# A change to a kernel

A Trainium2 kernel in raw Bass. Each change is traced through the code before it is run; then its result is given, and at the end why.

## The inputs

From the reference program:

~~~python
D_MODEL = 2048
BATCH = 1
SEQ = 256
DEPTH = 1
ATTN_WIDTH = D_MODEL // 2
HEAD_DIM_ATTN = 128
N_HEADS_ATTN = ATTN_WIDTH // HEAD_DIM_ATTN
DILATION_PATTERNS = ((128, 1), (512, 4), (2048, 16))
RET_WIDTH = D_MODEL // 2
N_HEADS_RET = 4
RET_V_DIM = RET_WIDTH // N_HEADS_RET
RET_QK_DIM = RET_V_DIM // 2
RET_CHUNK = 128
MIX_WIDTH = ATTN_WIDTH + RET_WIDTH
IN_SPLIT_SIZES = (ATTN_WIDTH, ATTN_WIDTH, ATTN_WIDTH, ATTN_WIDTH,
                  N_HEADS_RET * RET_QK_DIM, N_HEADS_RET * RET_QK_DIM, RET_WIDTH, RET_WIDTH)
IN_PROJ_WIDTH = sum(IN_SPLIT_SIZES)
IN_SPLIT_IDX = tuple(int(i) for i in np.cumsum(IN_SPLIT_SIZES)[:-1])
NORM_EPS = 1e-6
MASK_VALUE = -1e30
DEPTH_2 = 2
N_A = DEPTH_2 // 2
N_B = DEPTH_2 - N_A
A_QK_DIM = 128
A_V_DIM = 2 * A_QK_DIM
A_HEADS = D_MODEL // A_V_DIM
A_WIDTH = A_HEADS * A_V_DIM
B_HEAD_DIM = 128
B_HEADS = D_MODEL // B_HEAD_DIM
B_WIDTH = B_HEADS * B_HEAD_DIM
BLOCK = 128
NEG = -1e30
EPS = 1e-5
_drawn_inputs = setup_inputs
def setup_inputs(seed=0):
    out = dict(first_inputs(seed))
    for name, value in second_inputs(seed + 1).items():
        if name != "x":
            out[name + "_2"] = value
    return out
def setup_inputs(seed=0):
    import zlib
    import numpy as np
    out = dict(_drawn_inputs(seed))
    spreads = {}
    factors = {'norm_gain': 8.0,
     'b_ada': 3.62,
     'final_gain': 2.694,
     'b_mod_2': 5.839,
     'a_lam_k2_2': 8.0,
     'a_subln_g_2': 8.0,
     'kv_b_mod_2': 8.0}
    for name, (base, spread) in spreads.items():
        noise = np.random.default_rng([zlib.crc32(name.encode()), seed]).standard_normal(out[name].shape)
        drawn = base * np.exp(spread * noise) if base else spread * noise
        out[name] = __import__('jax').numpy.asarray(drawn.astype(out[name].dtype))
    for name, factor in factors.items():
        out[name] = (out[name] * factor).astype(out[name].dtype)
    return out
~~~

## The kernel

This version passes the check below. Parts that the changes do not touch are left out, as marked.

~~~python
import math
from contextlib import ExitStack
import numpy as np
import concourse.bass as bass
from concourse import mybir
F32 = mybir.dt.float32
F32R = mybir.dt.float32r
ALU = mybir.AluOpType
ACT = mybir.ActivationFunctionType
P = 128
D = 2048
SEQ = 256
TT = SEQ // P
KT = D // P
CHUNK = 512
STEP_KT = 2
STEPS = KT // STEP_KT
SLOTS = 8
LEAD = 4
GEMV_RING = 3
HEAD_RING = 5
TURN_BANKS = 4
TURNS = KT // 2
# ... lines 24 to 26 left out
FOX_HEADS = 16
HEAD = 128
WIDE = 256
QK_SCALE = HEAD ** -0.5
# ... lines 31 to 33 left out
NORM_EPS = 1e-6
EPS = 1e-5
LAM_INIT = 0.8 - 0.6 * math.exp(-0.3 * 0)
DN_ALPHA = (2.0 * 2) ** 0.25
(ADA_SHIFT, ADA_SCALE, ADA_GATE, A_SHIFT, A_SCALE, A_GATE, KV_SHIFT, KV_SCALE, B_SHIFT, B_SCALE,
# ... lines 39 to 45 stand in the diff
STEP_AT = {h: s for s, h in enumerate(STEP_HALVES)}
# ... lines 47 to 56 stand in the diff
SHORT = STEPS // 2
FIRST_PAIR = 2
HEAD_STEPS = 2 * HALF_KT
HEAD_TILES = 2 * KT
# ... lines 61 to 68 left out
VEC_FINAL = VEC_BIAS + MODS * KT
VEC_LN_G, VEC_LN_B = VEC_FINAL + KT, VEC_FINAL + 2 * KT
VECS = VEC_FINAL + 3 * KT
GATES = (ADA_GATE, A_GATE, B_GATE)
# ... lines 73 to 79 stand in the diff
        m, j = divmod(n - HEAD_STEPS, SHORT)
        return FIRST_ORDER[m], 0, m, j
# ... lines 82 to 112 left out
    for pair in range(PAIRS):
# ... lines 114 to 132 left out
def two_blocks(nc, a, out):
    UNITS = [DIL_HEADS + RET_HEADS, 2 * DIFF_HEADS, FOX_HEADS]
# ... lines 135 to 148 left out
        return 0 <= u < UNITS[layer] and not is_ret(layer, u) and (layer != 1 or u % 2 == 1)
    T = t_uses(UNITS, has_probs)
# ... lines 151 to 157 stand in the diff
        def sb(name, shape, dt=F32):
            return ctx.enter_context(nc.sbuf_tensor(name, shape, dt))
        def psum(name, shape):
            return ctx.enter_context(nc.psum_tensor(name, shape, F32))
        def sem(name):
            return ctx.enter_context(nc.semaphore(name))
# ... lines 164 to 169 stand in the diff
        with nc.sbuf_tensor("raw", [P, SLOTS, STEP_KT, CHUNK], F32) as raw:
            pass
        w_lo = sb("w_lo", [P, SLOTS, STEP_KT, CHUNK], F32R)
        gw = sb("gw", [P, GEMV_RING, D])
# ... lines 174 to 176 left out
        mod = sb("mod", [P, MODS, KT])
        scales = sb("scales", [P, 4, KT])
        kv_shift = sb("kv_shift", [P, KT])
        qk_t = sb("qk_t", [P, 2, 4 * P])
        probs = sb("probs", [P, 4 * 384])
        probs_t = sb("probs_t", [P, 2, 4 * P])
        bias = sb("bias", [P, 2, TT * SEQ])
        neg_max = sb("neg_max", [P, 4, TT])
        den = sb("den", [P, 4, TT])
        rden = sb("rden", [P, 4, TT])
        stats = sb("stats", [P, TT, 4, 6])
        moments = sb("moments", [P, TT, 2])
# ... lines 189 to 194 stand in the diff
        wf_hi = sb("wf_hi", [P, KT, FOX_HEADS], F32R)
        wf_lo = sb("wf_lo", [P, KT, FOX_HEADS], F32R)
        w_forget = probs[:, 512:512 + KT * FOX_HEADS].rearrange("p (k n) -> p k n", n=FOX_HEADS)
        ident = sb("ident", [P, P])
# ... lines 199 to 204 left out
        side = sb("side", [P, 2, CHUNK])
        banks = [psum(f"bank{i}", [P, CHUNK]) for i in range(8)]
        acc_banks, t_bank, s_banks, o_bank = banks[0:4], banks[4], banks[5:7], banks[7]
# ... lines 208 to 213 left out
        raw_landed = [sem(f"raw_landed{i}") for i in range(SLOTS)]
# ... lines 215 to 218 left out
        hi_ready = sem("hi_ready")
        lo_ready = sem("lo_ready")
        half_used = sem("half_used")
        parted = sem("parted")
        evacuated = sem("evacuated")
        gated = sem("gated")
        gate_stored = sem("gate_stored")
        gate_landed = sem("gate_landed")
        mod_ready = sem("mod_ready")
        tile_done = sem("tile_done")
# ... lines 229 to 236 left out
        summed = sem("summed")
        measured = sem("measured")
        gemv_used = sem("gemv_used")
        t_ready = sem("t_ready")
        t_free = sem("t_free")
        turned = sem("turned")
        turned_hi = sem("turned_hi")
        turned_lo = sem("turned_lo")
        shifted = sem("shifted")
# ... lines 246 to 257 left out
        scales_ready = sem("scales_ready")
# ... lines 259 to 266 left out
        normed = sem("normed")
        resid_ready = sem("resid_ready")
        var_ready = sem("var_ready")
        root_ready = sem("root_ready")
        squared = sem("squared")
# ... lines 272 to 277 stand in the diff
            eng.wait_ge(s, value)
        def decay_table(h):
            return area[:, K, h // 2, 1024 + (h % 2) * 512:1024 + (h % 2) * 512 + 512]
# ... lines 281 to 324 left out
        def turn_bank(m, r):
            return banks[4 + r % TURN_BANKS]
# ... lines 327 to 387 left out
        def _(pool):
# ... lines 389 to 406 left out
            def inverse_root(key):
                if key[0] == "head":
                    _, layer, u = key
                    n = HEAD_ROOTS[key]
                    pool.wait_ge(squared, TT * (n + 1))
                    nc.gpsimd.tensor_scalar(mean_sq[:], square_sums[:], 1.0 / WIDE, EPS if layer == 1 else NORM_EPS,
                                            ALU.mult, ALU.add).then_inc(meaned, 1)
                    pool.wait_ge(meaned, n + 1)
                elif key[0] == "x":
                    pool.wait_ge(consts_ready, 1)
                    pool.wait_ge(x_squared, TT)
# ... lines 418 to 431 stand in the diff
                for h in range(PAIR_STEPS):
                    for at, g in steps:
                        if h <= at < h + 1 and g + GEMV_RING < MODS * KT:
# ... lines 435 to 443 left out
            pool.wait_ge(raw_landed[1], 16)
# ... lines 445 to 453 left out
        def _(pe):
# ... lines 455 to 505 left out
            def turn_round(m, src, r):
                wait(pe, turned_lo, TURNS * (m - 1) + (r - TURN_BANKS + 1 if r >= TURN_BANKS else 0))
                bank = turn_bank(m, r)
                for k in range(2):
                    for tt in range(TT):
                        kt = 2 * r + k
                        last = nc.tensor.transpose(bank[:, k * SEQ + tt * P:k * SEQ + (tt + 1) * P],
                                                   src[:, tt, kt * P:(kt + 1) * P], ident[:])
                last.then_inc(turned, 1)
            def half(i, p0, c, j):
                if j == 0:
                    wait(pe, evacuated, i * 4 + (4 * p0 + 2 * c - 2))
                pe.wait_ge(lo_ready, i * 16 + (16 * p0 + STEPS * c + j + 1))
                products(c, j)
            def products(c, j):
                for k in range(STEP_KT):
# ... lines 522 to 537 stand in the diff
                    for j in range(STEPS - LEAD, STEPS):
                        if tt == 0:
                            pe.wait_ge(lo_ready, PAIR_STEPS * p + STEPS + j + 1)
                        for k in range(STEP_KT):
                            last = tile_products(1, j, k, tt)
                        if tt == TT - 1:
# ... lines 544 to 549 stand in the diff
                        for j in range(STEPS):
                            half(i, p0, c, j)
            def turn_and_pair(m, src, t_used):
                p = TURN_PAIR[m]
                pe.wait_ge(t_free, t_used)
                for r in range(TURN_BANKS):
                    turn_round(m, src, r)
                for c in range(2):
                    for j in range(STEPS):
                        if c == 0:
                            pe.wait_ge(turned_hi, TURNS * (m - 1) + j + 1)
                            pe.wait_ge(turned_lo, TURNS * (m - 1) + j + 1)
                        half(0, p, c, j)
                        if c == 0 and j < 2:
                            turn_round(m, src, TURN_BANKS + 2 * j)
                            turn_round(m, src, TURN_BANKS + 2 * j + 1)
# ... lines 566 to 677 left out
            for n in range(HEAD_STEPS, PAIR_STEPS * ATTENTION_PAIR[0]):
                short(n)
            attention_pair(4)
            attention_pair(5)
# ... lines 682 to 699 stand in the diff
            turn_and_pair(5, resid, T[("forget",)] + 1)
            attention_pair(24)
            attention_pair(25)
# ... lines 703 to 709 stand in the diff
            act.dma_start(ident[:], a["t_ident"]).then_inc(ident_landed, 16)
            def split_high(half, j, landed):
                b = j % LEAD
                act.wait_ge(raw_landed[j % SLOTS], landed)
                wait(act, half_used, half + (1 - LEAD))
                nc.scalar.copy(w_hi[:, b], raw[:, j % SLOTS]).then_inc(hi_ready, 1)
            def chunk_halves(i, scale, chunk, js):
                for j in js:
                    split_high(i * (STEPS * scale) + (STEPS * chunk + j), j,
                               i * (16 * scale) + 16 * (chunk + 1))
            def decay_powers(n):
                act.wait_ge(decay_ready, 1)
                act.wait_ge(head_lo, KT)
                wait(act, decay_used, n)
                nc.scalar.activation(side[:, 0], probs_t[:, 0], ACT.Exp, scale=decay[:, n:n + 1])
                nc.scalar.activation(side[:, 1], probs_t[:, 1], ACT.Exp,
                                     scale=decay[:, 4 + n:5 + n]).then_inc(decay_exped, 1)
            def keep(dst_of, scale):
                def copy_out(i, p0, c):
                    for tt in range(TT):
                        nc.scalar.activation(dst_of(i, p0, c, tt), acc_banks[2 * c + tt][:], ACT.Copy,
                                             scale=scale).then_inc(evacuated, 1)
                return copy_out
            def silu_gate(layer):
                def copy_out(i, p0, c):
                    for tt in range(TT):
# ... lines 736 to 741 stand in the diff
                    static = isinstance(i, int)
# ... lines 743 to 753 stand in the diff
                        log_sigmoid(1, TT * FOX_HEADS)
                    if copy_out and j == STEPS - 1:
                        act.wait_ge(half_used, i * 16 + (16 * p0 + h + 1))
                        copy_out(i, p0, c)
            def turn_plain(m):
                for r in range(TURNS):
                    act.wait_ge(turned, TURNS * (m - 1) + r + 1)
                    nc.scalar.copy(act_hi[:, 2 * r:2 * r + 2], banks[4 + r % TURN_BANKS][:].rearrange(
                        "p (k t) -> p k t", k=2)).then_inc(turned_hi, 1)
            def turn_scaled(m, n, shift):
                act.wait_ge(scales_ready, n)
                for r in range(TURNS):
                    turn_round(m, n, r, shift)
            def turn_round(m, n, r, shift):
                act.wait_ge(turned, TURNS * (m - 1) + r + 1)
                for k in range(2):
                    kt = 2 * r + k
                    last = nc.scalar.activation(act_hi[:, kt], turn_bank(m, r)[:, k * SEQ:(k + 1) * SEQ],
                                                ACT.Identity, scale=scales[:, n, kt:kt + 1],
                                                bias=shift[:, kt:kt + 1])
                last.then_inc(turned_hi, 1)
# ... lines 775 to 921 left out
            def keep_at(which, first, scale=1.0, col=0):
                return keep(lambda i, p0, c, tt: area[:, which, tt, bass.ds(
                    i * (2 * CHUNK) + (col + (2 * (p0 - first) + c) * CHUNK), CHUNK)], scale)
            def two_pairs(p0, copy_out):
                with act.Fori(0, 2) as i:
                    pair(i, p0, copy_out)
# ... lines 928 to 931 left out
            gate_rows_of(0)
            first_bias(1)
# ... lines 934 to 941 stand in the diff
            pair(0, 15, silu_gate(1))
            pair(0, 16, silu_gate(1))
            first_bias(2)
            turn_plain(3)
            gate_rows_of(1)
# ... lines 947 to 954 stand in the diff
            pair(0, 23, keep_at(Q, 23, QK_SCALE))
            pair(0, 24, keep_at(Q, 23, QK_SCALE))
# ... lines 957 to 964 left out
        def _(dve):
            chain = [0]
            def link(ins):
                chain[0] += 1
                ins.then_inc(dve_chain, 1)
                dve.wait_ge(dve_chain, chain[0])
            def chunk_halves(i, scale, chunk, js):
                for j in js:
# ... lines 973 to 978 stand in the diff
                nc.vector.tensor_tensor(w_lo[:, j % SLOTS], raw[:, j % SLOTS], w_hi[:, j % LEAD].bitcast(F32),
                                        ALU.subtract).then_inc(lo_ready, 1)
            def gemv_step(g):
# ... lines 982 to 985 left out
                nc.vector.tensor_tensor_reduce(out=w, in0=w, in1=c_act[:].rearrange("p (t n) -> p t n", t=TT),
                                               scale=1.0, scalar=0.0, op0=ALU.mult,
# ... lines 988 to 1080 left out
            def gate_y(layer):
                heads = ((4, 8, 10, 12), (2, 4, 6, 8), (4, 8, 12, 16))[layer]
                def take(i, p0, c):
                    p1 = p0 - GATE_PAIR[layer]
                    dve.wait_ge(finished, OUT0[layer] + heads[2 * p1 + c])
                    for tt in range(TT):
                        y = area[:, Q, tt, bass.ds(i * (2 * CHUNK) + (2 * p1 + c) * CHUNK, CHUNK)]
                        dve.wait_ge(evacuated, i * 4 + (4 * p0 + 2 * c + tt + 1))
                        nc.vector.tensor_tensor(y, y, side[:, tt], ALU.mult).then_inc(gated, 1)
                return take
            def add_out(layer):
                first = OUT_PAIR[layer]
                alpha = 1.0 if layer == 0 else DN_ALPHA
                def take(i, p0, c):
                    col = i * (2 * CHUNK) + (2 * (p0 - first) + c) * CHUNK
                    dve.wait_ge(half_used, i * 16 + (16 * p0 + STEPS * (c + 1)))
                    dve.wait_ge(gate_landed, 16 * (layer + 1))
                    for tt in range(TT):
                        nc.vector.tensor_tensor(side[:, tt], acc_banks[2 * c + tt][:], area[:, K, 0, bass.ds(col, CHUNK)],
                                                ALU.mult).then_inc(evacuated, 1)
                    for tt in range(TT):
                        x = resid[:, tt, bass.ds(col, CHUNK)]
# ... lines 1103 to 1108 stand in the diff
                                           resid[:, tt, bass.ds(col, CHUNK)]).then_inc(measured, 1)
                return take
            def last_out(i, p0, c):
                if c == 0:
                    add_out(2)(i, p0, c)
                    return
                gain, shift = row_places(2)
                half_row = [slice(n * D // 2, (n + 1) * D // 2) for n in range(2)]
# ... lines 1117 to 1123 stand in the diff
                                            ).then_inc(evacuated, 1)
                    dve.wait_ge(evacuated, 4 * p0 + 2 * c + tt + 1)
                    nc.vector.scalar_tensor_tensor(out=resid[:, tt, cols], in0=resid[:, tt, cols], scalar=DN_ALPHA,
# ... lines 1127 to 1133 stand in the diff
                    dve.wait_ge(rows_landed, 16 * 5)
                    for x in half_row:
# ... lines 1136 to 1142 stand in the diff
                                                       scalar=rstd[:, tt:tt + 1], in1=shift[:, x],
                                                       op0=ALU.mult, op1=ALU.add).then_inc(resid_ready, 1)
            def pair(p, take=None, last=False):
                gemv = gemv_steps(p)
                for h in range(PAIR_STEPS):
# ... lines 1148 to 1154 stand in the diff
                        if h <= at < h + 1:
                            gemv_step(g)
                            if g % KT == KT - 1:
                                finish_mod(g // KT)
                    if step:
                        values_step(*step)
                    if (p, h) == (FORGET_PAIR, FORGET_COPY):
                        dve.wait_ge(t_ready, T[("forget_rows",)] + 1)
                        for n, used in enumerate((forget_copied, t_free)):
                            cols = slice(n * P, (n + 1) * P)
# ... lines 1165 to 1168 left out
                    if (p, h) in NORM_ROW_AT:
                        norm_row(*NORM_ROW_AT[p, h])
# ... lines 1171 to 1176 stand in the diff
                    b = vecs[:, VEC_LN_B:VEC_LN_B + KT]
                    link(nc.vector.scalar_tensor_tensor(out=kv_shift[:], in0=mod[:, scale], scalar=1.0, in1=b,
                                                        op0=ALU.add, op1=ALU.mult))
                    link(nc.vector.tensor_tensor(kv_shift[:], kv_shift[:], shift, ALU.add))
                    shift = kv_shift[:]
                if gain is None:
                    nc.vector.tensor_scalar(scales[:, n], mod[:, scale], 1.0, None, ALU.add).then_inc(scales_ready, 1)
                else:
                    nc.vector.scalar_tensor_tensor(out=scales[:, n], in0=mod[:, scale], scalar=1.0,
# ... lines 1186 to 1193 stand in the diff
                    kt = 2 * r + k
                    nc.vector.tensor_scalar(side[:, r % 2, k * SEQ:(k + 1) * SEQ],
# ... lines 1196 to 1202 stand in the diff
                for r in range(TURNS):
                    dve.wait_ge(turned_hi, TURNS * (m - 1) + r + 1)
# ... lines 1205 to 1232 stand in the diff
                dve.wait_ge(rows_landed, 16 * (1, 3, 5)[layer])
                dve.wait_ge(normed, TT * layer + tt + 1)
                if layer == 0:
                    nc.vector.tensor_tensor(x, x, gain, ALU.mult).then_inc(resid_ready, 1)
                else:
                    link(nc.vector.tensor_tensor(x, x, gain, ALU.mult))
                    nc.vector.tensor_tensor(x, x, shift, ALU.add).then_inc(resid_ready, 1)
# ... lines 1240 to 1355 left out
            def make_lambda():
                for n in range(2):
                    nc.vector.tensor_tensor_reduce(
                        out=ls[:].rearrange("p a b -> p (a b)")[:, 0:HEAD], in0=probs[:, n * HEAD:(n + 1) * HEAD],
                        in1=probs[:, (2 + n) * HEAD:(3 + n) * HEAD], scale=1.0, scalar=0.0, op0=ALU.mult,
                        op1=ALU.add, accum_out=lam[:, n:n + 1]).then_inc(lam_products, 1)
# ... lines 1362 to 1366 left out
            def make_decay_table(h):
                dve.wait_ge(decay_exped, h + 1)
                nc.vector.tensor_tensor(decay_table(h), side[:, 0], side[:, 1], ALU.add).then_inc(decay_used, 1)
            head()
            front()
            pair(5, gate_y(0))
# ... lines 1373 to 1390 stand in the diff
            pair(23)
            pair(24)
# ... lines 1393 to 1399 left out
def weight_steps(inputs):
# ... lines 1401 to 1404 left out
    for n in range(HEAD_STEPS, FRONT_STEPS):
        q, kt0, _, j = short_of(n)
# ... lines 1407 to 1442 left out
~~~

## The check

Each version is built for the chip and then run in the instruction-level simulator with its race detector on. The run must end, and the outputs must be finite and agree with the reference within bounds. A version can fail by a data race, a semaphore race, a deadlock, NaN or inf, wrong values, a read of memory that it has not written, or a refusal by the build. The simulator fills memory that was never written with NaN and refuses most reads of bytes that still belong to an earlier tile.

## Change 1, to the kernel above

~~~diff
--- before.py
+++ after.py
@@ -39,7 +39,7 @@
  B_GATE) = range(11)
 MODS = 11
 PAIRS = 29
-PAIR_TILES = {2: 2, 3: 7, 4: 7, 5: 9, 6: 9, 7: 7, 8: 7, 9: 7, 10: 7, 11: 7, 12: 7, 13: 7, 14: 3, 15: 3, 16: 3, 17: 4,
+PAIR_TILES = {2: 2, 3: 7, 4: 7, 5: 9, 6: 10, 7: 8, 8: 5, 9: 7, 10: 7, 11: 7, 12: 7, 13: 7, 14: 3, 15: 3, 16: 3, 17: 4,
               18: 5, 19: 7, 20: 7, 21: 7, 22: 6, 23: 5, 24: 4, 25: 4, 26: 3}
 PAIR_STEPS = 2 * STEPS
 STEP_HALVES = (2, 5, 8, 11, 14, 17, 20, 23, 24, 26, 28, 30, 32, 34, 36, 38, 40, 42, 44, 46)
@@ -47,10 +47,15 @@
 ATTENTION_PAIR = (4, 14, 24)
 GATE_PAIR = (5, 15, 25)
 OUT_PAIR = (7, 17, 27)
+NORM_PAIR = (8, 18)
+TILE_ROUNDS = ((0, 0), (0, 1), (1, 0), (1, 1), (0, 2), (1, 2), (0, 3), (1, 3))
+BY_ACT = (1, 4)
+BY_DVE = (0, 2, 3, 5, 6, 7)
 TURN_PAIR = (0, 7, 9, 17, 19, 23, 27)
 FORGET_PAIR = 22
 FORGET_COPY, FORGET_TURN, FORGET_SIGMOID = 4, 6, 11
 NORM_ROW_AT = {(10, 3): (0, 0), (10, 10): (0, 1), (20, 3): (1, 0), (20, 10): (1, 1)}
+SQUARES_AT = {(7, 11): 0, (8, 3): 1, (8, 11): 2}
 DECAYS_AT, LAMBDA_AT, C_AT = (3, 1), (3, 4), (5, 1)
 DECAY_TABLE_AT = {(3, 6): 0, (3, 8): 1, (3, 10): 2, (3, 12): 3}
 HALF_KT = KT // 2
@@ -73,7 +78,7 @@
 def gemv_steps(pair):
     n = PAIR_TILES.get(pair, 0)
     first = HEAD_TILES + sum(k for p, k in PAIR_TILES.items() if p < pair)
-    begin, end = {2: (10, 16), 4: (1, 12), 5: (4, 16)}.get(pair, (1, 14))
+    begin, end = {2: (10, 16), 4: (1, 12), 5: (4, 16), 8: (1, 9), 18: (1, 9)}.get(pair, (1, 14))
     return [(begin + i * ((end - begin) / n), first + i) for i in range(n)]
 def short_of(n):
     if n < SECOND_AT:
@@ -151,7 +156,7 @@
     ROOTS = [("x",)]
     for layer in range(3):
         ROOTS += [("head", layer, u) for u in range(UNITS[layer]) if is_normed(layer, u)]
-        ROOTS.append(("norm", layer))
+        ROOTS += [("norm", layer, tt) for tt in range(TT)]
     HEAD_ROOTS = {key: n for n, key in enumerate(k for k in ROOTS if k[0] == "head")}
     ROOTS = {key: n for n, key in enumerate(ROOTS)}
     with ExitStack() as ctx:
@@ -164,6 +169,9 @@
         resid = sb("resid", [P, TT, D])
         act_hi = sb("act_hi", [P, KT, SEQ], F32R)
         act_lo = sb("act_lo", [P, KT, SEQ], F32R)
+        with nc.sbuf_tensor("q_and_k", [P, 2, TT, D], F32), \
+                nc.sbuf_tensor("early_hi", [P, LEAD, STEP_KT, CHUNK], F32R) as early_hi:
+            pass
         area = sb("area", [P, 3, TT, D])
         Q, K, V = 0, 1, 2
         w_hi = sb("w_hi", [P, LEAD, STEP_KT, CHUNK], F32R)
@@ -189,6 +197,8 @@
         mean_sq = sb("mean_sq", [P, TT])
         square_sums = sb("square_sums", [P, TT])
         squares = sb("squares", [P, WIDE])
+        chunk_squares = sb("chunk_squares", [P, TT, 4])
+        most_squares = sb("most_squares", [P, TT])
         rstd = sb("rstd", [P, TT])
         minus_half = sb("minus_half", [P, TT])
         forget = sb("forget", [P, TT * FOX_HEADS])
@@ -272,6 +282,9 @@
         x_squared = sem("x_squared")
         x_meaned = sem("x_meaned")
         meaned = sem("meaned")
+        chunk_squared = sem("chunk_squared")
+        tile_shifted = sem("tile_shifted")
+        tile_shifted_act = sem("tile_shifted_act")
         def wait(eng, s, value):
             if isinstance(value, int) and value <= 0:
                 return
@@ -418,14 +431,13 @@
                     nc.gpsimd.tensor_scalar(mean_sq[:], square_sums[:], 1.0 / D, NORM_EPS,
                                             ALU.mult, ALU.add).then_inc(x_meaned, 1)
                     pool.wait_ge(x_meaned, 1)
-                elif key == ("norm", 2):
+                else:
+                    _, layer = key
                     for tt in range(TT):
-                        pool.wait_ge(var_ready, 2 + tt + 1)
+                        pool.wait_ge(var_ready, TT * layer + tt + 1)
                         nc.gpsimd.tensor_tensor(rstd[:, tt:tt + 1], mean_sq[:, tt:tt + 1], minus_half[:, tt:tt + 1],
                                                 ALU.pow).then_inc(root_ready, 1)
                     return
-                else:
-                    pool.wait_ge(var_ready, key[1] + 1)
                 nc.gpsimd.tensor_tensor(rstd[:], mean_sq[:], minus_half[:], ALU.pow).then_inc(root_ready, 1)
             def loads_after(pair):
                 steps = gemv_steps(pair)
@@ -522,16 +534,16 @@
                     for tt in range(TT):
                         last = tile_products(c, j, k, tt)
                 last.then_inc(half_used, 1)
-            def tile_products(c, j, k, tt):
+            def tile_products(c, j, k, tt, w=None):
                 kt = STEP_KT * j + k
+                w = w_hi[:, j % LEAD] if w is None else w
                 dst = acc_banks[2 * c + tt][:]
                 hi = act_hi[:, kt, tt * P:(tt + 1) * P]
                 lo = act_lo[:, kt, tt * P:(tt + 1) * P]
-                nc.tensor.matmul(dst, hi, w_hi[:, j % LEAD, k], start=(kt == 0), stop=False)
+                nc.tensor.matmul(dst, hi, w[:, k], start=(kt == 0), stop=False)
                 nc.tensor.matmul(dst, hi, w_lo[:, j % SLOTS, k], start=False, stop=False)
-                return nc.tensor.matmul(dst, lo, w_hi[:, j % LEAD, k], start=False, stop=(kt == KT - 1))
-            def last_pair():
-                p = PAIRS - 1
+                return nc.tensor.matmul(dst, lo, w[:, k], start=False, stop=(kt == KT - 1))
+            def tiled_pair(p):
                 for h in range(PAIR_STEPS - LEAD):
                     half(0, p, h // STEPS, h % STEPS)
                 for tt in range(TT):
@@ -544,6 +556,48 @@
                             last.then_inc(half_used, 1)
                     if tt == 0:
                         last.then_inc(tile_done, 1)
+            def tile_round(m, i):
+                tt, q = TILE_ROUNDS[i]
+                wait(pe, turned_lo, TURNS * (m - 1) + (i - TURN_BANKS + 1 if i >= TURN_BANKS else 0))
+                for k in range(4):
+                    kt = 4 * q + k
+                    last = nc.tensor.transpose(turn_bank(m, i)[:, k * P:(k + 1) * P],
+                                               resid[:, tt, kt * P:(kt + 1) * P], ident[:])
+                last.then_inc(turned, 1)
+            def normed_pair(m, layer):
+                p = TURN_PAIR[m]
+                done = TURNS * (m - 1)
+                def tile_step(j, tt):
+                    if tt == 0:
+                        pe.wait_ge(lo_ready, PAIR_STEPS * p + j + 1)
+                    for k in range(STEP_KT):
+                        last = tile_products(0, j, k, tt, early_hi[:, j])
+                    return last
+                pe.wait_ge(t_free, T["end", layer])
+                pe.wait_ge(normed, TT * layer + 1)
+                tile_round(m, 0)
+                tile_round(m, 1)
+                pe.wait_ge(evacuated, 4 * p - 2)
+                for j in range(LEAD):
+                    pe.wait_ge(turned_hi, done + j // 2 + 1)
+                    pe.wait_ge(turned_lo, done + j // 2 + 1)
+                    tile_step(j, 0)
+                    if j == 2:
+                        pe.wait_ge(normed, TT * layer + 2)
+                        tile_round(m, 2)
+                        tile_round(m, 3)
+                for j in range(LEAD):
+                    pe.wait_ge(turned_hi, done + 2 + j // 2 + 1)
+                    pe.wait_ge(turned_lo, done + 2 + j // 2 + 1)
+                    tile_step(j, 1).then_inc(half_used, 1)
+                    if j in (0, 2):
+                        tile_round(m, 4 + j)
+                        tile_round(m, 5 + j)
+                for h in range(LEAD, PAIR_STEPS):
+                    if h < STEPS:
+                        pe.wait_ge(turned_hi, done + 4 + 2 * (h // 2 - 1))
+                        pe.wait_ge(turned_lo, done + 4 + 2 * (h // 2 - 1))
+                    half(0, p, h // STEPS, h % STEPS)
             def pairs(p0, n):
                 with pe.Fori(0, n) as i:
                     for c in range(2):
@@ -682,18 +736,16 @@
             attention_pair(6)
             pe.wait_ge(gated, 8)
             turn_and_pair(1, area[:, Q], T["end", 0])
-            pairs(8, 1)
-            pe.wait_ge(normed, TT)
-            turn_and_pair(2, resid, T["end", 0])
+            tiled_pair(8)
+            normed_pair(2, 0)
             pairs(10, 4)
             attention_pair(14)
             attention_pair(15)
             attention_pair(16)
             pe.wait_ge(gated, 16)
             turn_and_pair(3, area[:, Q], T["end", 1])
-            pairs(18, 1)
-            pe.wait_ge(normed, 2 * TT)
-            turn_and_pair(4, resid, T["end", 1])
+            tiled_pair(18)
+            normed_pair(4, 1)
             pairs(20, 2)
             forget_pair()
             pe.wait_ge(resid_ready, 2 * TT)
@@ -703,7 +755,7 @@
             attention_pair(26)
             pe.wait_ge(gated, 24)
             turn_and_pair(6, area[:, Q], T["end", 2])
-            last_pair()
+            tiled_pair(PAIRS - 1)
         @block.scalar
         def _(act):
             act.dma_start(resid[:, 0], a["x"][0, 0:P]).then_inc(x_landed[0], 16)
@@ -736,6 +788,48 @@
                         wait(act, gated, i * 4 + (8 * layer + 4 * (p0 - GATE_PAIR[layer]) + 2 * c + tt - 1))
                         nc.scalar.activation(side[:, tt], acc_banks[2 * c + tt][:], ACT.Silu).then_inc(evacuated, 1)
                 return copy_out
+            def split_early(p, h):
+                act.wait_ge(raw_landed[h], 16 * (2 * p + 1))
+                nc.scalar.copy(early_hi[:, h], raw[:, h]).then_inc(hi_ready, 1)
+            def square_chunk(n):
+                act.wait_ge(summed, TT * (n + 1))
+                for tt in range(TT):
+                    wait(act, chunk_squared, TT * n + tt)
+                    nc.scalar.activation(probs_t[:, 0], resid[:, tt, n * CHUNK:(n + 1) * CHUNK], ACT.Square,
+                                         accum_out=chunk_squares[:, tt, n:n + 1]).then_inc(chunk_squared, 1)
+            def tile_round(m, n, i, shift):
+                tt, q = TILE_ROUNDS[i]
+                layer = n - 1
+                if i in BY_ACT:
+                    act.wait_ge(turned, TURNS * (m - 1) + i + 1)
+                    wait(act, turned_lo, TURNS * (m - 1) + BY_ACT[0] + 1 if i != BY_ACT[0] else TURNS * (m - 1))
+                    full = probs_t[:, 1]
+                    for k in range(4):
+                        kt = 4 * q + k
+                        last = nc.scalar.activation(full[:, k * P:(k + 1) * P], turn_bank(m, i)[:, k * P:(k + 1) * P],
+                                                    ACT.Identity, scale=scales[:, n, kt:kt + 1],
+                                                    bias=shift[:, kt:kt + 1])
+                    last.then_inc(tile_shifted_act, 1)
+                    act.wait_ge(tile_shifted_act, len(BY_ACT) * layer + BY_ACT.index(i) + 1)
+                else:
+                    act.wait_ge(tile_shifted, len(BY_DVE) * layer + BY_DVE.index(i) + 1)
+                    full = side[:, BY_DVE.index(i) % 2]
+                nc.scalar.copy(act_hi[:, 4 * q:4 * q + 4, tt * P:(tt + 1) * P],
+                               full.rearrange("p (k t) -> p k t", k=4)).then_inc(turned_hi, 1)
+            def turn_tiles(m, n, shift):
+                act.wait_ge(scales_ready, n)
+                chunk = 2 * TURN_PAIR[m]
+                tile_round(m, n, 0, shift)
+                tile_round(m, n, 1, shift)
+                chunk_halves(0, 2, chunk, (4, 5))
+                tile_round(m, n, 2, shift)
+                tile_round(m, n, 3, shift)
+                tile_round(m, n, 4, shift)
+                chunk_halves(0, 2, chunk, (6,))
+                tile_round(m, n, 5, shift)
+                chunk_halves(0, 2, chunk, (7,))
+                tile_round(m, n, 6, shift)
+                tile_round(m, n, 7, shift)
             def pair(i, p0, copy_out, last=False):
                 for h in range(PAIR_STEPS):
                     c, j = h // STEPS, h % STEPS
@@ -743,11 +837,17 @@
                     step = steps_of(p0, h) if static else None
                     if step:
                         scores_step(*step)
-                    if not (last and h >= PAIR_STEPS - LEAD):
+                    if static and p0 in NORM_PAIR and h >= PAIR_STEPS - LEAD:
+                        split_early(p0 + 1, h + LEAD - PAIR_STEPS)
+                    elif static and p0 - 1 in NORM_PAIR and h < LEAD:
+                        pass
+                    elif not (last and h >= PAIR_STEPS - LEAD):
                         chunk_halves(i, 2, 2 * p0 + (h + LEAD) // STEPS, [(h + LEAD) % STEPS])
                     if step:
                         exp_step(*step)
                         values_step(*step)
+                    if static and (p0, h) in SQUARES_AT:
+                        square_chunk(SQUARES_AT[p0, h])
                     if static and (p0, h) == C_AT:
                         silu_of_c(2)
                     if static and (p0, h) == (FORGET_PAIR, FORGET_SIGMOID):
@@ -934,8 +1034,9 @@
             turn_plain(1)
             pair(0, 7, None)
             pair(0, 8, None)
-            turn_scaled(2, 1, mod[:, A_SHIFT])
-            two_pairs(9, keep_at(Q, 9, QK_SCALE))
+            turn_tiles(2, 1, mod[:, A_SHIFT])
+            pair(0, 9, keep_at(Q, 9, QK_SCALE))
+            pair(0, 10, keep_at(Q, 9, QK_SCALE))
             two_pairs(11, keep_at(K, 11))
             pair(0, 13, keep_at(V, 13))
             pair(0, 14, keep_at(V, 13))
@@ -947,8 +1048,9 @@
             norm_rows(1)
             pair(0, 17, None)
             pair(0, 18, None)
-            turn_scaled(4, 2, kv_shift[:])
-            two_pairs(19, keep_at(K, 19))
+            turn_tiles(4, 2, kv_shift[:])
+            pair(0, 19, keep_at(K, 19))
+            pair(0, 20, keep_at(K, 19))
             pair(0, 21, keep_at(V, 21))
             pair(0, 22, keep_at(V, 21))
             turn_scaled(5, 3, mod[:, B_SHIFT])
@@ -973,6 +1075,10 @@
                     dve.wait_ge(hi_ready, i * (STEPS * scale) + (STEPS * chunk + j + 1))
                     nc.vector.tensor_tensor(w_lo[:, j % SLOTS], raw[:, j % SLOTS],
                                             w_hi[:, j % LEAD].bitcast(F32), ALU.subtract).then_inc(lo_ready, 1)
+            def split_early(p, h):
+                dve.wait_ge(hi_ready, PAIR_STEPS * p + h + 1)
+                nc.vector.tensor_tensor(w_lo[:, h], raw[:, h], early_hi[:, h].bitcast(F32), ALU.subtract
+                                        ).then_inc(lo_ready, 1)
             def split_low(n):
                 j = n % STEPS
                 dve.wait_ge(hi_ready, n + 1)
@@ -1103,6 +1209,8 @@
                         dve.wait_ge(evacuated, i * 4 + (4 * p0 + 2 * c + tt + 1))
                         nc.vector.scalar_tensor_tensor(out=x, in0=x, scalar=alpha, in1=side[:, tt], op0=ALU.mult,
                                                        op1=ALU.add).then_inc(summed, 1)
+                    if layer == 0:
+                        return
                     for tt in range(TT):
                         dve.wait_ge(summed, i * 4 + (8 * layer + 4 * (p0 - first) + 2 * c + tt + 1))
                         nc.vector.bn_stats(stats[:, tt, 2 * (p0 - first) + c],
@@ -1117,7 +1225,7 @@
                 cols = slice(D - CHUNK, D)
                 for tt in range(TT):
                     if tt == 0:
-                        dve.wait_ge(tile_done, 1)
+                        dve.wait_ge(tile_done, 3)
                     else:
                         dve.wait_ge(half_used, PAIR_STEPS * PAIRS)
                     nc.vector.tensor_tensor(side[:, tt], acc_banks[2 * c + tt][:], area[:, K, 0, cols], ALU.mult
@@ -1127,7 +1235,7 @@
                                                    in1=side[:, tt], op0=ALU.mult, op1=ALU.add).then_inc(summed, 1)
                     dve.wait_ge(summed, 8 * 2 + 6 + tt + 1)
                     nc.vector.bn_stats(stats[:, tt, 3], resid[:, tt, cols]).then_inc(measured, 1)
-                    dve.wait_ge(measured, 8 * 2 + 6 + tt + 1)
+                    dve.wait_ge(measured, TT + 8 + 6 + tt + 1)
                     link(nc.vector.bn_aggr(moments[:, tt], stats[:, tt]))
                     nc.vector.tensor_scalar(mean_sq[:, tt:tt + 1], moments[:, tt, 1:2], EPS, None, ALU.add
                                             ).then_inc(var_ready, 1)
@@ -1136,7 +1244,7 @@
                         nc.vector.scalar_tensor_tensor(out=resid[:, tt, x], in0=resid[:, tt, x],
                                                        scalar=moments[:, tt, 0:1], in1=gain[:, x],
                                                        op0=ALU.subtract, op1=ALU.mult).then_inc(normed, 1)
-                    dve.wait_ge(root_ready, ROOTS[("norm", 2)] + tt + 1)
+                    dve.wait_ge(root_ready, ROOTS["norm", 2, tt] + 1)
                     for n, x in enumerate(half_row):
                         dve.wait_ge(normed, 2 * TT + 2 * tt + n + 1)
                         nc.vector.scalar_tensor_tensor(out=resid[:, tt, x], in0=resid[:, tt, x],
@@ -1148,7 +1256,12 @@
                     step = steps_of(p, h)
                     if step:
                         scores_step(*step)
-                    if not (last and h >= PAIR_STEPS - LEAD):
+                    if p in NORM_PAIR and h >= PAIR_STEPS - LEAD:
+                        if h < PAIR_STEPS - 1:
+                            split_early(p + 1, h + LEAD - PAIR_STEPS)
+                    elif p - 1 in NORM_PAIR and h < LEAD:
+                        pass
+                    elif not (last and h >= PAIR_STEPS - LEAD):
                         chunk_halves(0, 2, 2 * p + (h + LEAD) // STEPS, [(h + LEAD) % STEPS])
                     finish_late(p, h)
                     for at, g in gemv:
@@ -1171,6 +1284,10 @@
                     if take and h % STEPS == STEPS - 1:
                         take(0, p, h // STEPS)
             def turn_scaled(m, n, shift, scale):
+                shift = scale_turn(n, shift, scale)
+                for r in range(TURNS):
+                    turn_round(m, n, r, shift)
+            def scale_turn(n, shift, scale):
                 gain = {0: VEC_GAIN, 1: VEC_FINAL, 2: VEC_LN_G}.get(n)
                 dve.wait_ge(mod_ready, scale - 1)
                 if n == 2:
@@ -1186,8 +1303,7 @@
                                                    in1=vecs[:, gain:gain + KT], op0=ALU.add, op1=ALU.mult
                                                    ).then_inc(scales_ready, 1)
                 dve.wait_ge(scales_ready, n)
-                for r in range(TURNS):
-                    turn_round(m, n, r, shift)
+                return shift
             def turn_round(m, n, r, shift):
                 dve.wait_ge(turned_hi, TURNS * (m - 1) + r + 1)
                 for k in range(2):
@@ -1196,7 +1312,7 @@
                                             turn_bank(m, r)[:, k * SEQ:(k + 1) * SEQ],
                                             scales[:, n, kt:kt + 1], shift[:, kt:kt + 1], ALU.mult, ALU.add
                                             ).then_inc(shifted, 1)
-                dve.wait_ge(shifted, 2 * (TURNS * (n - 1) + r + 1))
+                dve.wait_ge(shifted, 2 * (r + 1))
                 nc.vector.tensor_tensor(act_lo[:, 2 * r:2 * r + 2], side[:, r % 2].rearrange("p (k t) -> p k t", k=2),
                                         act_hi[:, 2 * r:2 * r + 2].bitcast(F32), ALU.subtract).then_inc(turned_lo, 1)
             def turn_plain(m):
@@ -1205,28 +1321,113 @@
                     nc.vector.tensor_tensor(act_lo[:, 2 * r:2 * r + 2],
                                             banks[4 + r % TURN_BANKS][:].rearrange("p (k t) -> p k t", k=2),
                                             act_hi[:, 2 * r:2 * r + 2].bitcast(F32), ALU.subtract).then_inc(turned_lo, 1)
-            def root_mean_square(key, eps):
-                link(nc.vector.tensor_tensor(mean_sq[:], moments[:, :, 0], moments[:, :, 0], ALU.mult))
-                nc.vector.scalar_tensor_tensor(out=mean_sq[:], in0=mean_sq[:], scalar=eps, in1=moments[:, :, 1],
-                                               op0=ALU.add, op1=ALU.add).then_inc(var_ready, 1)
-            def measure(layer):
-                dve.wait_ge(measured, 4 * TT * (layer + 1))
-                nc.vector.bn_aggr(moments[:, 0], stats[:, 0])
-                link(nc.vector.bn_aggr(moments[:, 1], stats[:, 1]))
+            def square_most():
+                dve.wait_ge(chunk_squared, 3 * TT)
+                link(nc.vector.tensor_tensor(most_squares[:], chunk_squares[:, :, 0], chunk_squares[:, :, 1], ALU.add))
+                link(nc.vector.tensor_tensor(most_squares[:], most_squares[:], chunk_squares[:, :, 2], ALU.add))
+                link(nc.vector.tensor_scalar(most_squares[:], most_squares[:], 1.0 / D, NORM_EPS, ALU.mult, ALU.add))
+            def norm_tiles(layer, m, n, shift, scale):
+                p0 = NORM_PAIR[layer]
+                cols = slice(D - CHUNK, D)
+                x = resid[:, :, cols]
+                steps = PAIR_STEPS * (p0 + 1)
                 if layer == 0:
-                    root_mean_square(("norm", layer), NORM_EPS)
-                else:
-                    nc.vector.tensor_scalar(mean_sq[:], moments[:, :, 1], EPS, None, ALU.add).then_inc(var_ready, 1)
-            def norm(layer):
-                measure(layer)
-                dve.wait_ge(root_ready, ROOTS[("norm", layer)] + 1)
-                for tt in range(TT):
-                    x, r = resid[:, tt], rstd[:, tt:tt + 1]
+                    square_most()
+                shift = scale_turn(n, shift, scale)
+                dve.wait_ge(gate_landed, 16 * (layer + 1))
+                def gate_tile(tt):
+                    if tt == 0:
+                        dve.wait_ge(tile_done, layer + 1)
+                    else:
+                        dve.wait_ge(half_used, steps)
+                    nc.vector.tensor_tensor(side[:, tt], acc_banks[2 + tt][:], area[:, K, 0, cols], ALU.mult
+                                            ).then_inc(evacuated, 1)
+                def sum_tile(tt):
+                    dve.wait_ge(evacuated, 4 * p0 + 2 + tt + 1)
+                    nc.vector.scalar_tensor_tensor(out=x[:, tt], in0=x[:, tt], scalar=DN_ALPHA if layer else 1.0,
+                                                   in1=side[:, tt], op0=ALU.mult, op1=ALU.add).then_inc(summed, 1)
+                def measure_tile(tt):
+                    dve.wait_ge(summed, 8 * layer + 6 + tt + 1)
                     if layer == 0:
-                        nc.vector.tensor_scalar(x, x, r, None, ALU.mult).then_inc(normed, 1)
+                        wait(dve, measured, tt)
+                        nc.vector.tensor_tensor_reduce(out=probs_t[:, 0], in0=x[:, tt], in1=x[:, tt], scale=1.0,
+                                                       scalar=0.0, op0=ALU.mult, op1=ALU.add,
+                                                       accum_out=chunk_squares[:, tt, 3:4]).then_inc(measured, 1)
                     else:
-                        nc.vector.tensor_scalar(x, x, moments[:, tt, 0:1], r, ALU.subtract, ALU.mult
+                        nc.vector.bn_stats(stats[:, tt, 3], x[:, tt]).then_inc(measured, 1)
+                def spread_tile(tt):
+                    if layer == 0:
+                        dve.wait_ge(measured, tt + 1)
+                        nc.vector.scalar_tensor_tensor(out=mean_sq[:, tt:tt + 1], in0=chunk_squares[:, tt, 3:4],
+                                                       scalar=1.0 / D, in1=most_squares[:, tt:tt + 1], op0=ALU.mult,
+                                                       op1=ALU.add).then_inc(var_ready, 1)
+                    else:
+                        dve.wait_ge(measured, TT + 6 + tt + 1)
+                        link(nc.vector.bn_aggr(moments[:, tt], stats[:, tt]))
+                        nc.vector.tensor_scalar(mean_sq[:, tt:tt + 1], moments[:, tt, 1:2], EPS, None, ALU.add
+                                                ).then_inc(var_ready, 1)
+                def norm_tile(tt):
+                    dve.wait_ge(root_ready, ROOTS["norm", layer, tt] + 1)
+                    y, r = resid[:, tt], rstd[:, tt:tt + 1]
+                    if layer == 0:
+                        nc.vector.tensor_scalar(y, y, r, None, ALU.mult).then_inc(normed, 1)
+                    else:
+                        nc.vector.tensor_scalar(y, y, moments[:, tt, 0:1], r, ALU.subtract, ALU.mult
                                                 ).then_inc(normed, 1)
+                def shift_round(i):
+                    dve.wait_ge(turned, TURNS * (m - 1) + i + 1)
+                    _, q = TILE_ROUNDS[i]
+                    for k in range(4):
+                        kt = 4 * q + k
+                        last = nc.vector.tensor_scalar(side[:, BY_DVE.index(i) % 2, k * P:(k + 1) * P],
+                                                       turn_bank(m, i)[:, k * P:(k + 1) * P], scales[:, n, kt:kt + 1],
+                                                       shift[:, kt:kt + 1], ALU.mult, ALU.add)
+                    last.then_inc(tile_shifted, 1)
+                def low_round(i):
+                    tt, q = TILE_ROUNDS[i]
+                    dve.wait_ge(turned_hi, TURNS * (m - 1) + i + 1)
+                    if i in BY_ACT:
+                        full = probs_t[:, 1]
+                    else:
+                        full = side[:, BY_DVE.index(i) % 2]
+                    tile = (slice(None), slice(4 * q, 4 * q + 4), slice(tt * P, (tt + 1) * P))
+                    nc.vector.tensor_tensor(act_lo[tile], full.rearrange("p (k t) -> p k t", k=4),
+                                            act_hi[tile].bitcast(F32), ALU.subtract).then_inc(turned_lo, 1)
+                def whole_round(i):
+                    if i in BY_DVE:
+                        shift_round(i)
+                    low_round(i)
+                gate_tile(0)
+                sum_tile(0)
+                measure_tile(0)
+                spread_tile(0)
+                split_early(p0 + 1, LEAD - 1)
+                norm_tile(0)
+                gate_tile(1)
+                shift_round(0)
+                sum_tile(1)
+                low_round(0)
+                measure_tile(1)
+                spread_tile(1)
+                low_round(1)
+                norm_tile(1)
+                chunk = 2 * p0 + 2
+                chunk_halves(0, 2, chunk, (4,))
+                whole_round(2)
+                whole_round(3)
+                whole_round(4)
+                whole_round(5)
+                chunk_halves(0, 2, chunk, (5, 6))
+                whole_round(6)
+                whole_round(7)
+                chunk_halves(0, 2, chunk, (7,))
+            def to_norm(layer, m, n, shift, scale):
+                def take(i, p0, c):
+                    if c == 0:
+                        add_out(layer)(i, p0, c)
+                    else:
+                        norm_tiles(layer, m, n, shift, scale)
+                return take
             def norm_row(layer, tt):
                 gain, shift = row_places(layer)
                 x = resid[:, tt]
@@ -1373,18 +1574,14 @@
             pair(6, gate_y(0))
             turn_plain(1)
             pair(7, add_out(0))
-            pair(8, add_out(0))
-            norm(0)
-            turn_scaled(2, 1, mod[:, A_SHIFT], A_SCALE)
+            pair(8, to_norm(0, 2, 1, mod[:, A_SHIFT], A_SCALE))
             for p in range(9, 15):
                 pair(p)
             pair(15, gate_y(1))
             pair(16, gate_y(1))
             turn_plain(3)
             pair(17, add_out(1))
-            pair(18, add_out(1))
-            norm(1)
-            turn_scaled(4, 2, mod[:, KV_SHIFT], KV_SCALE)
+            pair(18, to_norm(1, 4, 2, mod[:, KV_SHIFT], KV_SCALE))
             for p in range(19, 23):
                 pair(p)
             turn_scaled(5, 3, mod[:, B_SHIFT], B_SCALE)
~~~

### Trace

1. The hunks, in order.
 - PAIR_TILES and the `gemv_steps` window: pairs 6, 7, 8 take 10, 8, 5 tiles; pairs 8 and 18 use steps 1 to 9.
 - New tables NORM_PAIR, TILE_ROUNDS, BY_ACT, BY_DVE, SQUARES_AT; a norm root per tile.
 - `early_hi`, allocated after `q_and_k` and released together with it, under `area`; new `chunk_squares` and `most_squares`; three new semaphores.
 - Pool: one root per tile for every layer.
 - PE: `tile_products` takes a weight; `last_pair` becomes `tiled_pair(p)`; new `tile_round` and `normed_pair` for pairs 9 and 19.
 - ACT: `split_early`, `square_chunk`, `tile_round`, `turn_tiles`; `pair` skips or redirects four splits; `two_pairs` unrolled.
 - DVE: `split_early`, an early return in `add_out(0)`, changed counts in `last_out`, `scale_turn`, `square_most`, `norm_tiles`, `to_norm`.

2. PAIR_TILES. Old pairs 6 to 8: 9+7+7 = 23; new: 10+8+5 = 23, so later pairs keep their first tile. Does the modulation arrive in time for pair 8's norm? HEAD_TILES is 32, and pairs 2 to 8 add 2+7+7+9+10+8+5 = 48, giving 80 = 5·16. Mods 0 to 4 are finished, A_SCALE (4) among them, before `take` runs at h = 15. Closed.

3. Place of `early_hi`. Its 4·2·512 = 4096 floats sit after 2·2·2048 = 8192 floats of `q_and_k`, hence exactly on `area[:, V]`. Is V still live? The printed writes are `keep_at(V, 13)` and `keep_at(V, 21)`, later than pairs 9 and 19. The attention that reads V precedes pairs 7 and 17. The places of the norm rows (`row_places`) are left out, so an overlap there cannot be decided.

4. Roots and counts. Pool raises `root_ready` once per tile, and ROOTS now has one entry per tile. `var_ready` at `TT * layer + tt + 1` matches the one increment in each `spread_tile`. `measured`: layer 0 gives 2, layer 1 gives 8, so `last_out`'s `TT + 8 + 6 + tt + 1` is right. `tile_done` reaches 1, 2, 3 over the tiled pairs; right. `shifted` is now raised only by turn 5, which fits `2 * (r + 1)`.

5. `tiled_pair(8)`. Twelve calls of `half`, then four increments at tt = 1: 16, so `half_used` stands at 144 after pair 8. The consumers `half_used, i * 16 + (16 * p0 + h + 1)` confirm that it counts finished steps.

6. The four early splits. At pair 8, h = 12, ACT runs `split_early(9, 0)`, waiting for `raw_landed[0]` at 16·19 = 304, the same value `chunk_halves` would give for chunk 18. It raises `hi_ready` to 145. DVE waits for `PAIR_STEPS * p + h + 1` = 145. DVE's h = 15 split is moved into `norm_tiles`, after `spread_tile(0)`. No cycle here: `gate_tile(0)` needs `tile_done` 1, which depends on pair 8's own weights only.

7. `square_chunk`. At (7, 11) ACT waits for `summed` 2, raised by DVE's take at h = 7; at (8, 11) it waits for 6, raised at pair 8, h = 7. Both come earlier in DVE's order. `add_out(0)` no longer raises `measured`, and `norm_tiles` counts from 0. Closed.

8. First transposes for m = 2, where `done` = 8. DVE: `norm_tile(0)` gives `normed` 1; PE issues rounds 0 and 1. `pe.wait_ge(evacuated, 4 * p - 2)` is 34 = 4·8+2, met by pair 8's c = 0. DVE `shift_round(0)` raises `tile_shifted` to 1; ACT round 0 copies the high part, `turned_hi` 9. ACT round 1 uses `probs_t[:, 1]`, `turned_hi` 10. DVE's `low_round(0)` and `low_round(1)` bring `turned_lo` to 10.

9. PE, first loop over j: j = 0 and 1 need `turned_hi` 9, j = 2 and 3 need 10; `lo_ready` 145 to 148 come from `split_early`. At j = 2, `normed` 2 is met and rounds 2 and 3 are transposed; their `turned_lo` wait is void because i < 4. These `tile_step(j, 0)` calls carry no increment. `half_used` remains 144.

10. PE, second loop, j = 0: `pe.wait_ge(turned_hi, done + 2 + j // 2 + 1)` is 8+2+0+1 = 11. Only after it does `tile_step(j, 1).then_inc(half_used, 1)` raise `half_used` to 145. Who raises `turned_hi` to 11? Only ACT's `tile_round(m, n, 2, shift)`, the third in its order.

11. ACT's order in `turn_tiles`: rounds 0 and 1, then `chunk_halves(0, 2, chunk, (4, 5))`, then round 2. With `chunk = 2 * TURN_PAIR[m]` = 18, the first split has half = 8·18+4 = 148. `split_high` runs `wait(act, half_used, half + (1 - LEAD))`, so 148−3 = 145.
 Is that value what slot 0 of `w_hi` needs? Its last reader was pair 8's step 12, number 140, satisfied at 141; pair 9's step 0 lives in `early_hi`. The printed wait nonetheless demands 145, and the diff leaves that line as it was.

12. Can anything else raise either counter? DVE after `norm_tile(1)` does `chunk_halves(0, 2, chunk, (4,))`, which waits for `hi_ready` 149, the increment of the very split ACT has not reached. So DVE stands before `whole_round(2)`. Pool and the DMA queues raise neither `half_used` nor `turned_hi` in the printed lines. ACT waits for `half_used` 145 from PE; PE waits for `turned_hi` 11 from ACT. The Trainium skill's overview says that each engine has its own instruction stream and that they synchronize only through semaphores; its PSUM page calls the ScalarE queue strict FIFO, so round 2 cannot pass the waiting split. The cycle holds on every schedule.

13. Remaining places. Split 6 wants 147, i.e. step 2 at tt = 1, which needs `turned_hi` 12, after round 3: satisfiable where it stands. Split 7 wants 148, likewise. Pair 19 repeats the cycle with the same offsets. New operands are SBUF or PSUM reads on ACT and DVE, and Pool touches SBUF only. The new tensors add only 40 bytes per partition.

14. Weighing. The hidden row places leave a possible overlap on V, but nothing printed shows one. The cycle at pair 9 is certain: ACT stops at split 4 wanting 145, PE at step 0 of the second tile wanting 11, DVE at `hi_ready` 149. The forecast is a deadlock when the run reaches the first normed pair.

Verdict before the run: it deadlocks (chance of passing: 4 in 100).

### Result

The version deadlocked.

~~~text
DeadlockException: Deadlock detected!
simulate(): machine quiescent with 18 timeline(s) still parked — deadlock:
  core 0 I-10688: parked on SemWait { wait: SyncWait { sync_type: semaphore, id: 125, ant_name: Some("hi_ready"), wait_mode: sem_ge_imm, wait_value: Some(149), wait_reg: None }, receive_overhead_ns: 7 }
  core 0 I-12369: parked on SemWait { wait: SyncWait { sync_type: semaphore, id: 127, ant_name: Some("half_used"), wait_mode: sem_ge_reg, wait_value: None, wait_reg: Some("SP_tmp_241") }, receive_overhead_ns: 0 }
  core 0 I-3072: parked on SemWait { wait: SyncWait { sync_type: semaphore, id: 149, ant_name: Some("turned_hi"), wait_mode: sem_ge_imm, wait_value: Some(11), wait_reg: None }, receive_overhead_ns: 12 }
[cut]
~~~

## Trying a fix

Steps 10 to 12 found this cycle: `turned_hi` 11 is PE's wait, `hi_ready` 149 DVE's. The cut hides ACT's `half_used` 145. The register wait on `half_used` is likely the loader's. Splits 4 to 7 at both normed pairs should look back eight halves, since `early_hi` skips four.

~~~diff
--- before.py
+++ after.py
@@ -761,13 +761,13 @@
             act.dma_start(resid[:, 0], a["x"][0, 0:P]).then_inc(x_landed[0], 16)
             act.dma_start(ident[:], a["t_ident"]).then_inc(ident_landed, 16)
-            def split_high(half, j, landed):
+            def split_high(half, j, landed, back=LEAD):
                 b = j % LEAD
                 act.wait_ge(raw_landed[j % SLOTS], landed)
-                wait(act, half_used, half + (1 - LEAD))
+                wait(act, half_used, half + (1 - back))
                 nc.scalar.copy(w_hi[:, b], raw[:, j % SLOTS]).then_inc(hi_ready, 1)
-            def chunk_halves(i, scale, chunk, js):
+            def chunk_halves(i, scale, chunk, js, back=LEAD):
                 for j in js:
                     split_high(i * (STEPS * scale) + (STEPS * chunk + j), j,
-                               i * (16 * scale) + 16 * (chunk + 1))
+                               i * (16 * scale) + 16 * (chunk + 1), back)
             def decay_powers(n):
                 act.wait_ge(decay_ready, 1)
@@ -822,11 +822,11 @@
                 tile_round(m, n, 0, shift)
                 tile_round(m, n, 1, shift)
-                chunk_halves(0, 2, chunk, (4, 5))
+                chunk_halves(0, 2, chunk, (4, 5), 2 * LEAD)
                 tile_round(m, n, 2, shift)
                 tile_round(m, n, 3, shift)
                 tile_round(m, n, 4, shift)
-                chunk_halves(0, 2, chunk, (6,))
+                chunk_halves(0, 2, chunk, (6,), 2 * LEAD)
                 tile_round(m, n, 5, shift)
-                chunk_halves(0, 2, chunk, (7,))
+                chunk_halves(0, 2, chunk, (7,), 2 * LEAD)
                 tile_round(m, n, 6, shift)
                 tile_round(m, n, 7, shift)
~~~

Splits 4 to 7 of pair 9 now wait for `half_used` 141 to 144, exactly the last readers of the four `w_hi` slots, all raised in pair 8. Rounds 2 to 7 then follow without a cycle, and pair 19 likewise. Step 8 still waits for 149, the reader of step 4. No count or space changes. The remaining risk is a second fault: the left-out row places may overlap `early_hi` on V. Chance of passing: 80 in 100.

The patched version passed the check.

The pass confirms that splits 4 to 7 of pair 9 can wait for `half_used` 141 to 144 and that the run then gets past both normed pairs, with no second fault that the check finds; the patched version was not run on a chip. The patch cures the fault. It adds no order and gives up no part of the change, and pair 19 shares the mended `turn_tiles`. The try's "likely the loader's" rests on left-out lines.

## Why change 1 failed

The rule comes from the code: a slot-reuse wait must cover the slot's last reader, and it may name a later step only if that step can finish without work that stands behind the wait. `half + (1 - LEAD)` names the last reader itself only while the step `LEAD` before also uses its `w_hi` slot. Before the change, steps 0 to 3 of pair 9 lay in `w_hi`, and no split stood between rounds of `turn_scaled`. On a chip the same semaphore cycle would hang (not run).

The trace in hindsight. The forecast was right, and by the real cause; steps 10 to 12 decided it. One side remark is false. Step 9: "their `turned_lo` wait is void because i < 4"; for m = 2 the value is 8·1 + 0 = 8, a real wait, already met by `turn_plain(1)`. Step 3 left an overlap of `early_hi` with the norm rows open, resting on unseen `row_places`; the patched version keeps `early_hi` and passes, so the check finds no such fault there. The repeat at pair 19 was not reached in the failing run.

To carry over. When some steps of a ring move to another buffer, recompute every slot-reuse wait that counts steps, and check that the step it names does not depend on work queued behind that wait on the same engine.
